# A change to a kernel

A Trainium2 kernel in Tile. Each change is traced through the code before it is run; then its result is given, and at the end why.

## The inputs

From the reference program:

~~~python
D_MODEL = 1024
BATCH = 1
SEQ = 512
DEPTH = 2
RET_HEAD_DIM = 128
RET_WIDTH = D_MODEL // 2
RET_HEADS = RET_WIDTH // RET_HEAD_DIM
HGRN_HEAD_DIM = 128
HGRN_WIDTH = D_MODEL - RET_WIDTH
HGRN_HEADS = HGRN_WIDTH // HGRN_HEAD_DIM
MIX_WIDTH = RET_WIDTH + HGRN_WIDTH
IN_WIDTHS = [RET_WIDTH] * 4 + [HGRN_WIDTH] * 5
IN_COLS = sum(IN_WIDTHS)
RET_CHUNK = 128
HGRN_CHUNK = 64
ROPE_BASE = 10000.0
N_EXPERTS = 16
CAPACITY_FACTOR = 2
EXPERT_FF = 1024
NORM_EPS = 1e-6
kernel_name = "hymba_style_retention_hgrn2_expert_choice_encoder"
_drawn_inputs = setup_inputs
def setup_inputs(seed: int = 0) -> dict:
    key = jax.random.key(seed)
    ks = jax.random.split(key, 14)
    f32 = jnp.float32
    x = jax.random.normal(ks[0], (BATCH, SEQ, D_MODEL), f32)
    norm1_g = 1.0 + 0.02 * jax.random.normal(ks[1], (DEPTH, D_MODEL), f32)
    w_in = jax.random.normal(ks[2], (DEPTH, D_MODEL, IN_COLS), f32) * D_MODEL ** -0.5
    ret_norm_g = 1.0 + 0.02 * jax.random.normal(ks[3], (DEPTH, RET_WIDTH), f32)
    hgrn_norm_g = 1.0 + 0.02 * jax.random.normal(ks[4], (DEPTH, HGRN_WIDTH), f32)
    w_out = jax.random.normal(ks[5], (DEPTH, MIX_WIDTH, D_MODEL), f32) * MIX_WIDTH ** -0.5
    lower_bounds = 0.1 * jax.random.normal(ks[6], (DEPTH, HGRN_WIDTH), f32)
    norm2_g = 1.0 + 0.02 * jax.random.normal(ks[7], (DEPTH, D_MODEL), f32)
    w_router = jax.random.normal(ks[8], (DEPTH, D_MODEL, N_EXPERTS), f32) * D_MODEL ** -0.5
    w_gate = jax.random.normal(ks[9], (DEPTH, N_EXPERTS, D_MODEL, EXPERT_FF), f32) * D_MODEL ** -0.5
    w_up = jax.random.normal(ks[10], (DEPTH, N_EXPERTS, D_MODEL, EXPERT_FF), f32) * D_MODEL ** -0.5
    w_down = jax.random.normal(ks[11], (DEPTH, N_EXPERTS, EXPERT_FF, D_MODEL), f32) * EXPERT_FF ** -0.5
    final_norm_g = 1.0 + 0.02 * jax.random.normal(ks[12], (D_MODEL,), f32)
    return {"x": x, "norm1_g": norm1_g, "w_in": w_in, "ret_norm_g": ret_norm_g,
            "hgrn_norm_g": hgrn_norm_g, "w_out": w_out, "lower_bounds": lower_bounds,
            "norm2_g": norm2_g, "w_router": w_router, "w_gate": w_gate, "w_up": w_up,
            "w_down": w_down, "final_norm_g": final_norm_g}
def setup_inputs(seed=0):
    import zlib
    import numpy as np
    out = dict(_drawn_inputs(seed))
    spreads = {}
    factors = {'ret_norm_g': 8.966,
     'hgrn_norm_g': 8.664,
     'lower_bounds': 7.022,
     'final_norm_g': 8.324,
     'norm2_g': 4.857}
    for name, (base, spread) in spreads.items():
        noise = np.random.default_rng([zlib.crc32(name.encode()), seed]).standard_normal(out[name].shape)
        drawn = base * np.exp(spread * noise) if base else spread * noise
        out[name] = __import__('jax').numpy.asarray(drawn.astype(out[name].dtype))
    for name, factor in factors.items():
        out[name] = (out[name] * factor).astype(out[name].dtype)
    return out
~~~

## The kernel

This version passes the check below. Parts that the changes do not touch are left out, as marked.

~~~python
from collections import deque
from contextlib import ExitStack
import numpy as np
import concourse.bass as bass
import concourse.tile as tile
from concourse import mybir
F32 = mybir.dt.float32
F32R = mybir.dt.float32r
BF = mybir.dt.bfloat16
U8 = mybir.dt.uint8
AF = mybir.ActivationFunctionType
OP = mybir.AluOpType
P = 128
S = 512
D = 1024
NT = S // P
ND = D // P
NH = 4
DEPTH = 2
NE = 16
CAP = 64
EPS = 1e-6
LEVELS = (2, 4, 8, 16, 32, 64)
N_SLOTS = 22
PIECES = ((0, 512), (512, 256), (768, 256))
# ... lines 26 to 56 left out
class Kernel:
    def __init__(self, ctx, tc, a, out, depth=DEPTH, dump=None):
        self.tc, self.nc, self.a, self.out = tc, tc.nc, a, out
        self.depth, self.dump = depth, dump or {}
        pool = lambda name, bufs, **k: ctx.enter_context(tc.tile_pool(name=name, bufs=bufs, **k))
# ... lines 62 to 64 left out
        self.t4 = pool("t4", 6)
# ... lines 66 to 74 left out
    def slot(self, shape, dt=F32):
        if not self.free:
            raise MemoryError(f"no slot: {[t.name for _, t in self.owner.values()]} {list(self.loaded)}")
        i = self.free.popleft()
        self.n += 1
        t = self.sp.tile([P] + list(shape), dt, tag=f"s{i}", name=f"s{i}_{self.n}")
        self.owner[id(t)] = (i, t)
        return t
    def put(self, *tiles):
        for t in tiles:
            i, _ = self.owner.pop(id(t))
            self.free.append(i)
    def tmp2(self, dt=F32, shape=(512,)):
        self.n += 1
        return self.t2.tile([P] + list(shape), dt, tag="t2", name=f"t2_{self.n}")
    def tmp4(self, shape=(1024,), dt=F32):
        self.n += 1
        return self.t4.tile([P] + list(shape), dt, tag="t4", name=f"t4_{self.n}")
    def small(self, shape, dt=F32, tag=None, bufs=None):
        self.n += 1
        tag = tag or "sm" + "x".join(map(str, shape))
        return self.sm.tile([P] + list(shape), dt, tag=tag, name=f"sm_{self.n}", bufs=bufs)
    def pj(self):
        self.n += 1
        return self.ps.tile([P, 512], F32, tag="pj", name=f"pj_{self.n}", bufs=4)
    def pb(self):
        self.n += 1
        return self.ps.tile([P, 512], F32, tag="pb", name=f"pb_{self.n}", bufs=4)
# ... lines 103 to 139 left out
    def pump(self, until=None, ahead=99, kinds=None):
        while self.wq:
            if until is None:
                if not self.free or self.early() >= self.EARLY or kinds and self.wq[0][0][0] not in kinds or \
                        sum(1 for k in self.loaded if not kinds or k[0] in kinds) >= ahead:
                    return
            key = self.wq[0][0]
            self.load(*self.wq.popleft())
            if key == until:
                return
    def load(self, key, src, shape):
        t = self.slot(shape)
        for i, part in enumerate(src if isinstance(src, list) else [src]):
            dst = t[:, i] if isinstance(src, list) else t
            self.nc.sync.dma_start(dst if len(part.shape) > 2 or isinstance(src, list) else dst.rearrange("p k c -> p (k c)"), part)
        self.loaded[key] = t
    def early(self):
        return sum(1 for k in self.loaded if k[1] > self.layer)
    def take(self, key):
        if key not in self.loaded:
            self.pump(until=key)
        return self.loaded.pop(key)
    def consts(self):
        nc, a, cp = self.nc, self.a, self.cp
        self.rows = self.tmp2(shape=(P,))[:16]
        nc.sync.dma_start(self.rows, a["norm1_g"].rearrange("l (h p) -> (l h) p", p=P))
        self.ident = cp.tile([P, P], F32, name="ident")
        nc.sync.dma_start(self.ident, a["ident"])
        self.eps = cp.tile([P, 1], F32, name="eps")
        nc.vector.memset(self.eps, EPS)
        self.root()
        self.pick = cp.tile([P, 2, NH + 32], F32, name="pick")
        nc.vector.memset(self.pick, 0.0)
        for i, x in enumerate((1.0, 0.25)):
            nc.vector.memset(self.pick[:, i, NH:NH + 1], x)
    def norm_gain(self):
        nc = self.nc
        pt = self.pb()
        nc.tensor.transpose(pt[:, :16], self.rows, self.ident[:16, :16])
        self.cols1 = self.cp.tile([P, 16], F32, name="cols1")
        nc.vector.tensor_copy(self.cols1, pt[:, :16])
    def const_rows(self):
        self.rows = self.tmp2(shape=(P,))[:24]
        for i, nm in enumerate(("ret_norm_g", "hgrn_norm_g", "lower_bounds")):
            self.nc.sync.dma_start(self.rows[8 * i:8 * i + 8], self.a[nm].rearrange("l (h p) -> (l h) p", p=P))
        self.rows2 = self.tmp2(shape=(2 * P,))[:8]
        self.nc.sync.dma_start(self.rows2, self.a["norm2_g"].rearrange("l (j p) -> (l j) p", p=2 * P))
    def more_consts(self):
        nc, a, cp = self.nc, self.a, self.cp
        q = nc.gpsimd
        pt = self.pb()
        nc.tensor.transpose(pt[:, :24], self.rows, self.ident[:24, :24])
        for i in range(2):
            nc.tensor.transpose(pt[:, 24 + 8 * i:32 + 8 * i], self.rows2[:, self.apart(0, i)], self.ident[:8, :8])
        self.cols = cp.tile([P, 40], F32, name="cols")
        nc.vector.tensor_copy(self.cols[:, :24], pt[:, :24])
        nc.vector.tensor_copy(self.cols[:, 24:].rearrange("p (j two) -> p two j", two=2),
                              pt[:, 24:40].rearrange("p (two j) -> p two j", two=2))
        self.lmask = cp.tile([P, len(LEVELS), P], U8, name="lmask")
        lm = self.tmp4([len(LEVELS), P])
        q.dma_start(lm, a["lmask"])
        nc.gpsimd.tensor_copy(self.lmask, lm)
        for nm, shape in (("slots", [CAP]), ("sel", [NH + 1 + NT]), ("two", [P]), ("fold", [NE]), ("dec_k", [NH, 2])):
            t = cp.tile([P] + shape, F32, name=nm)
            setattr(self, nm, t)
            q.dma_start(t, a[nm])
        turns = self.tmp2(shape=(P + 2,))
        nc.gpsimd.memset(turns, 0.0)
        nc.gpsimd.memset(self.view(turns, 1, [[2, P // 2 + 1]]), 1.0)
        self.parity = cp.tile([P, P + 2], F32R, name="parity")
        nc.gpsimd.tensor_copy(self.parity, turns)
        self.selR = cp.tile([P, NH + 1], F32R, name="selR")
        nc.gpsimd.tensor_copy(self.selR, self.sel[:, :NH + 1])
        u = self.tmp2(shape=(P,))
        q.dma_start(u, a["upto"])
        self.upto, self.all = cp.tile([P, P], BF, name="upto"), cp.tile([P, P], BF, name="all")
        nc.gpsimd.tensor_copy(self.upto, u)
        nc.gpsimd.memset(self.all, 1.0)
        self.lower_bound()
    def lower_bound(self):
        nc, cp = self.nc, self.cp
        lb = cp.tile([P, 8, 4], F32, name="lbwork")
        l0, l1 = self.cols[:, 16:20], self.cols[:, 20:24]
        v = nc.vector
        v.tensor_tensor(lb[:, 0], l0, l1, op=OP.max)
        v.tensor_tensor(lb[:, 1], l0, lb[:, 0], op=OP.subtract)
        v.tensor_tensor(lb[:, 2], l1, lb[:, 0], op=OP.subtract)
        nc.scalar.activation(lb[:, 1:3], lb[:, 1:3], AF.Exp)
        v.tensor_tensor(lb[:, 3], lb[:, 1], lb[:, 2], op=OP.add)
# ... lines 229 to 231 left out
        v.tensor_tensor(lb[:, 5], lb[:, 1], lb[:, 2], op=OP.add)
        v.tensor_tensor(lb[:, 6], lb[:, 5], lb[:, 1], op=OP.subtract)
        v.tensor_scalar(lb[:, 7], lb[:, 6], -1.0, 1.0, op0=OP.mult, op1=OP.add)
        self.lb, self.omlb = lb[:, 6], lb[:, 7]
    @staticmethod
    def apart(lo, k):
        at = lo + k // 2 * 2 * P + k % 2
        return slice(at, at + 2 * P - 1, 2)
    def view(self, t, off, dims):
        return bass.AP(tensor=t.tensor, offset=t.offset + off, ap=[list(t.ap[0])] + [list(d) for d in dims])
    def squares(self, tt, part, lo, n, engine):
        nc = self.nc
        hv, s = self.h[tt // 2][:, tt % 2, lo:lo + n], self.ss[:, part, tt:tt + 1]
        junk = self.tmp2(BF)[:, :n]
        if engine is nc.scalar:
            nc.scalar.activation(junk, hv, AF.Square, accum_out=s)
        else:
            nc.vector.scalar_tensor_tensor(junk, hv, 1.0, hv, op0=OP.mult, op1=OP.mult, accum_out=s)
    def new_squares(self):
        self.ss = self.small([3, NT], tag="ss", bufs=2)
    def root(self):
        self.nc.scalar.activation(self.small([1], tag="root", bufs=1), self.eps, AF.Sqrt)
    def idle(self, n):
        pt, x = self.pb(), self.picked[0][0].rearrange("p t c -> p (t c)")
        for _ in range(n):
            self.nc.tensor.matmul(pt, lhsT=x[:, :P], rhs=x[:, :512], start=True, stop=True)
    def rstd(self, a, b):
        r = self.small([NT], tag="r")[:, a:b]
        for _ in self.rstd_steps(a, b, r):
            pass
        return r
    def rstd_steps(self, a, b, out):
        nc, v = self.nc, self.nc.vector
        w = self.small([3, NT], tag="rstd")[:, :, a:b]
        v.scalar_tensor_tensor(w[:, 0], self.ss[:, 0, a:b], D * EPS, self.ss[:, 1, a:b], op0=OP.add, op1=OP.add)
        nc.scalar.activation(w[:, 1], w[:, 0], AF.Sqrt, scale=1.0 / D)
        yield
        v.reciprocal(w[:, 1], w[:, 1])
        v.tensor_tensor(w[:, 2], w[:, 1], w[:, 1], op=OP.mult)
        v.scalar_tensor_tensor(w[:, 2], w[:, 2], -0.5 / D, w[:, 0], op0=OP.mult, op1=OP.mult)
        v.scalar_tensor_tensor(out, w[:, 2], 1.5, w[:, 1], op0=OP.add, op1=OP.mult)
    def load_h(self, src):
        self.h = [self.slot([2, D]) for _ in range(2)]
        for tt in range(NT):
            self.nc.sync.dma_start(self.h[tt // 2][:, tt % 2], src[:, tt])
    def begin(self, l):
        self.mix_layer, self.nsplit, self.parts, self.wo = l, 0, {}, {}
        self.turned = {}
    def turn_in(self, ks, banks):
        for tt in range(NT):
            for k, pt in zip(ks, banks):
                self.nc.tensor.transpose(pt[:, tt * P:(tt + 1) * P], self.h[tt // 2][:, tt % 2, k * P:(k + 1) * P],
                                         self.ident)
        self.turned.update(zip(ks, banks))
    def gain1(self, k):
        return self.cols1[:, 8 * self.mix_layer + k:8 * self.mix_layer + k + 1]
    def evacuate_turned(self, k, x, engine):
        if engine is self.nc.scalar:
            engine.activation(x, self.turned[k], AF.Copy, scale=self.gain1(k))
        else:
            engine.tensor_scalar(x, self.turned[k], self.gain1(k), None, op0=OP.mult)
        self.turned[k] = (x,)
    def norm1(self, l):
        nc, v = self.nc, self.nc.vector
        if l == 0:
            self.begin(0)
            self.new_squares()
            self.norm_gain()
            banks = [self.pj() for _ in range(4)] + [self.pb() for _ in range(4)]
            self.turn_in(range(ND), banks)
            for tt in range(NT):
                self.squares(tt, 0, 0, 512, nc.scalar)
                self.squares(tt, 1, 512, 512, v)
        r = self.rstd(0, NT)
        if l > 0:
            self.evacuate_turned(6, self.xg[:, 2], v)
            for t in self.h:
                nc.gpsimd.dma_start(self.hd[:, 2 * self.h.index(t):2 * self.h.index(t) + 2], t)
        self.put(*self.h)
        if l > 0:
            self.split(0)
        self.evacuate_turned(0, self.tmp2(), nc.scalar)
        if l == 0:
            self.split(0)
        pr = self.pj()
        for tt in range(NT):
            nc.tensor.matmul(pr[:, tt * P:(tt + 1) * P], lhsT=r[:, tt:tt + 1].to_broadcast([P, P]), rhs=self.ident,
                             start=True, stop=True)
        rb = self.tmp2()
# ... lines 321 to 323 left out
        for k in range(ND):
            H, L = self.xH[k // 4][:, k % 4], self.xL[k // 4][:, k % 4]
            t = self.turned.pop(k)
            if k % 2 == 0:
                pair = self.tmp4([2, S])
            x = pair[:, k % 2]
            if isinstance(t, tuple):
# ... lines 331 to 334 left out
            if k == 0:
                nc.scalar.activation(rb, pr, AF.Copy)
                v.tensor_tensor(L, x, H, op=OP.subtract)
                if l > 0:
                    self.evacuate_turned(7, self.xg[:, 3], v)
                continue
            if late:
                v.tensor_tensor(*late, op=OP.subtract)
                late = None
            if k % 2:
                nc.gpsimd.tensor_tensor(L, x, H, op=OP.subtract)
            else:
                late = L, x, H
# ... lines 348 to 351 left out
    WAITS, RATE = (1, 1, 2), 0.7
    EARLY = 5
    COSTS = (1.2, 1.3, 0.65, 1.9)
    BUDGET = (1.0, 1.2, 1.0, 0.9, 2.2, 1.3)
    GROUPS = (4, 5, 6, 7, 0, 1, 2, 3, 8)
    def split(self, upto):
        nc = self.nc
        while self.nsplit <= min(upto, 4 * len(self.GROUPS) - 1):
            i = self.nsplit
            self.nsplit += 1
# ... lines 362 to 367 left out
            nc.scalar.activation(wh, src, AF.Copy)
            e = nc.gpsimd if self.GROUPS[i // 4] in (7, 2) and i % 2 or i == 0 else nc.vector
            e.tensor_tensor(low, src, wh, op=OP.subtract)
            self.parts[i] = part
            if jj:
                self.put(self.raw)
    def proj(self, n, natural, evacuate):
        nc = self.nc
        pg = [self.pj() for _ in range(4)]
        for q in range(4):
            self.split(4 * n + q + 1)
            part = self.parts.pop(4 * n + q)
            wh, low = part[:, 0], part[:, 1]
            order = [(c, k2) for k2 in range(2) for c in range(4)] if n == 0 and q < 3 else \
                [(c, k2) for c in range(4) for k2 in range(2)]
            for i, (c, k2) in enumerate(order):
                cs = slice(c * P, (c + 1) * P)
                k = 2 * q + k2
                H, L = wh[:, k2], low[:, k2]
# ... lines 387 to 389 left out
                else:
                    ops = ((H[:, cs], xh), (L[:, cs], xh), (H[:, cs], xl))
                for m, (lhsT, rhs) in enumerate(ops):
                    nc.tensor.matmul(pg[c], lhsT=lhsT, rhs=rhs, start=(k == 0 and m == 0), stop=(k == ND - 1 and m == 2))
                if k == ND - 1:
                    evacuate(c, pg[c])
# ... lines 396 to 399 left out
    def forget(self, l, d, c, ps):
        nc = self.nc
        F, K = self.F[c // 2][:, c % 2, d], self.K[c // 2][:, c % 2, d]
        nc.scalar.activation(F, ps, AF.Sigmoid)
        nc.scalar.activation(K, ps, AF.Sigmoid, scale=-1.0)
        if l > 0:
            lb, om = self.lb[:, c:c + 1], self.omlb[:, c:c + 1]
            nc.vector.tensor_scalar(F, F, om, lb, op0=OP.mult, op1=OP.add)
            nc.vector.tensor_scalar(K, K, om, None, op0=OP.mult)
    def silu_q(self, c, ps):
        nc = self.nc
        if c == 0:
            self.q = self.slot([NH, S])
        sg = self.tmp2()
        nc.scalar.activation(sg, ps, AF.Sigmoid)
        nc.vector.scalar_tensor_tensor(self.q[:, c], ps, P ** -0.5, sg, op0=OP.mult, op1=OP.mult)
    def copy_out(self, name, c, ps):
        if c == 0:
            setattr(self, name, self.slot([NT, 512]))
        self.nc.scalar.activation(getattr(self, name)[:, c], ps, AF.Copy)
    def gate_out(self, name, row, c, ps):
        nc = self.nc
        if c == 0:
            setattr(self, name, self.slot([NH, S]))
        sg = self.tmp2()
        nc.scalar.activation(sg, ps, AF.Sigmoid)
        nc.vector.scalar_tensor_tensor(getattr(self, name)[:, c], ps, self.cols[:, row + c:row + c + 1], sg,
                                       op0=OP.mult, op1=OP.mult)
    def rotate(self, name, c, ps):
        nc = self.nc
        if c == 0:
            setattr(self, name, self.slot([NH, S]))
        dst = getattr(self, name)[:, c]
        sw = self.tmp2()
        nc.scalar.activation(sw[0:64], ps[64:128], AF.Copy)
        nc.scalar.activation(sw[64:128], ps[0:64], AF.Copy)
        nc.vector.tensor_tensor(dst, ps, self.rope[:, 0], op=OP.mult)
        nc.gpsimd.tensor_tensor(sw, sw, self.rope[:, 1], op=OP.mult)
        self.add_late(dst, sw)
    def add_late(self, *sums):
        if self.left:
            dst, x = self.left
            self.nc.vector.tensor_tensor(dst, dst, x, op=OP.add)
        self.left = sums
    def level_keys(self, kt, k0, m):
        kv = kt.rearrange("p (j two i) -> p j two i", two=2, i=m)
        for e in range(2):
            src = k0[:, 1 - e].rearrange("p (j two i) -> p j two i", two=2, i=m)[:, :, e]
            self.nc.scalar.activation(kv[:, :, e], src, AF.Copy)
        return kt
    def hgrn_pair(self, hp):
        nc, v = self.nc, self.nc.vector
        heads = (2 * hp, 2 * hp + 1)
        F, K = self.F[hp], self.K[hp]
        Q = self.slot([2, 2, S])
# ... lines 455 to 481 left out
        X = {}
# ... lines 483 to 515 left out
        W = {}
# ... lines 517 to 554 left out
    def tile_outputs(self, W, val, c, AT, qb, qf):
        nc = self.nc
        po = self.pb()
        for b in range(NT):
            ops = [(val[:, b, c * P:(c + 1) * P], AT[:, b])]
            if b > 0:
                ops.append((W[3][:, b - 1], qf[:, (b - 1) * P:b * P]))
            if b < NT - 1:
                ops.append((W[2][:, b], qb[:, b * P:(b + 1) * P]))
            for i, (lhsT, rhs) in enumerate(ops):
                nc.tensor.matmul(po[:, b * P:(b + 1) * P], lhsT=lhsT, rhs=rhs, start=(i == 0), stop=(i == len(ops) - 1))
        return po
    def hgrn(self):
        for hp in range(2):
            yield from self.hgrn_pair(hp)
        self.put(self.q, self.v2)
# ... lines 571 to 592 left out
    def row(self, r):
        pt = self.pb()
        col = self.selR[:, r:r + 1].to_broadcast([P, P])
        for x in self.rH, self.rL:
            self.nc.tensor.matmul(pt, lhsT=col, rhs=x, start=(x is self.rH), stop=(x is self.rL))
        return pt
    def retention(self):
# ... lines 600 to 605 left out
        W, X, AT = {}, {}, {}
        def keys(c):
            sc, pk = self.pb().rearrange("p (b t) -> p b t", b=NT), self.pb().rearrange("p (b t) -> p b t", b=NT)
            X[c] = self.slot([4, 3, P])
            W[c], AT[c] = [X[c][:, i] for i in range(4)], self.tmp2(shape=(NT, P))
            for b in range(NT):
                bs = slice(b * P, (b + 1) * P)
                nc.tensor.transpose(pk[:, b], self.rk[:, c, bs], self.ident)
                nc.tensor.matmul(sc[:, b], lhsT=self.rk[:, c, bs], rhs=self.rq[:, c, bs], start=True, stop=True)
            for d in range(2):
                nc.scalar.activation(W[c][d], pk[:, 1 - d:4 - d], AF.Copy, scale=self.dec_k[:, c, 1 - d:2 - d])
            nc.vector.tensor_tensor(AT[c], sc, dec_in[:, c, None].to_broadcast([P, NT, P]), op=OP.mult)
        def states(c):
            g = float((1.0 - 2.0 ** (-5.0 - c)) ** P)
            self.states(W[c], self.rv, c, lambda d, b: g)
            q = self.rq[:, c].rearrange("p (b t) -> p b t", b=NT)
            for d in range(2):
                nc.gpsimd.tensor_tensor(W[c][d], q[:, d:d + 3], dec_q[:, c, 1 - d, None].to_broadcast([P, 3, P]),
                                        op=OP.mult)
        def out(c):
            zb, zf = (W[c][d].rearrange("p b t -> p (b t)") for d in range(2))
            po = self.tile_outputs(W[c], self.rv, c, AT[c], zb, zf)
            nc.scalar.activation(self.ro[:, c], po, AF.Copy)
            self.rsq[c] = AT[c].rearrange("p b t -> p (b t)")
            nc.scalar.activation(self.rsq[c], po, AF.Square)
            self.put(X[c])
        for c in range(NH):
            sq = self.hsq if c == 0 else self.tmp2()
            nc.gpsimd.tensor_tensor(sq, self.oh[:, c], self.oh[:, c], op=OP.mult)
            if c > 0:
                nc.gpsimd.tensor_tensor(self.hsq, self.hsq, sq, op=OP.add)
        for c in range(NH + 1):
            if c < NH:
# ... lines 639 to 647 left out
    def mixed(self, k, x):
        for H, L, i in zip(self.mH, self.mL, (0, 2 * P)):
            yield H[:, k], L[:, k], x[:, i:i + 2 * P]
    def norms(self):
# ... lines 652 to 654 left out
        for c in range(NH):
# ... lines 656 to 658 left out
            for H, L, x in self.mixed(c, o):
                nc.scalar.activation(H, x, AF.Copy)
                nc.gpsimd.tensor_tensor(L, x, H, op=OP.subtract)
            yield 1.3
        self.put(self.ro, self.rg)
# ... lines 664 to 667 left out
    def mix_out(self, row, c, ps):
        nc = self.nc
        o = self.oh[:, c]
        sg, w = self.tmp2(), self.tmp2()
        nc.scalar.activation(sg, ps, AF.Sigmoid)
        nc.vector.scalar_tensor_tensor(w, ps, self.cols[:, row + c:row + c + 1], sg, op0=OP.mult, op1=OP.mult)
        nc.vector.tensor_tensor(o, o, w, op=OP.mult)
        for i in (c - 1, c) if c == NH - 1 else (c - 1,):
            if i >= 0:
                for H, L, x in self.mixed(NH + i, self.oh[:, i]):
                    nc.scalar.activation(H, x, AF.Copy)
                    nc.vector.tensor_tensor(L, x, H, op=OP.subtract)
    def wout_split(self, l):
        nc = self.nc
        for f in range(2):
            for j in range(2):
                raw = self.take(("out", l, f, j))
                wh, low = self.slot([4, 512], F32R), self.slot([4, 512], F32R)
                for i in range(2):
                    part = slice(2 * i, 2 * i + 2)
                    nc.scalar.activation(wh[:, part], raw[:, part], AF.Copy)
                    (nc.vector if i or f > j else nc.gpsimd).tensor_tensor(low[:, part], raw[:, part], wh[:, part], op=OP.subtract)
                    yield 0.6
                self.put(raw)
                self.wo[f, j] = (wh, low)
    def lead(self, gen, side=None, budget=0.0):
        credit = 0.0
        for _ in gen:
            self.pump(ahead=2, kinds=("in", "out"))
            credit += budget
            while side is not None and credit > 0.0:
                cost = next(side, None)
                if cost is None:
                    break
                credit -= cost
    def mixer(self, l):
        nc = self.nc
        self.norm1(l)
        self.rope = self.tmp4([2, S])
        nc.sync.dma_start(self.rope, self.a["rope"])
        if l == 0:
            self.const_rows()
        self.lead(self.proj(0, False, self.silu_q))
        if l == 0:
            self.more_consts()
        self.F = [self.slot([2, 2, S]) for _ in range(2)]
        self.K = [self.slot([2, 2, S]) for _ in range(2)]
        for n, d in ((1, 1), (2, 0)):
            self.lead(self.proj(n, False, lambda c, ps: self.forget(l, d, c, ps)))
        self.oh = None
        self.hsq = self.t2.tile([P, S], F32, name=f"hsq{l}", tag="tn", bufs=1)
        hg = self.hgrn()
        B = self.BUDGET
        self.lead(self.proj(3, True, lambda c, ps: self.copy_out("v2", c, ps)), hg, B[0])
        self.left = ()
        for n, nm in ((4, "rq"), (5, "rk")):
            self.lead(self.proj(n, False, lambda c, ps: self.rotate(nm, c, ps)), hg, B[n - 3])
        self.add_late()
        self.lead(self.proj(6, True, lambda c, ps: self.copy_out("rv", c, ps)), hg, B[3])
        wo = self.wout_split(l)
        def eighth():
            yield from hg
            yield from self.retention()
            for _ in range(4):
                yield next(wo)
        side = eighth()
        self.lead(self.proj(7, False, lambda c, ps: self.gate_out("rg", 4 * l, c, ps)), side, B[4])
        for _ in side:
            pass
        def ninth():
            yield from self.norms()
            yield from wo
        side = ninth()
        self.lead(self.proj(8, False, lambda c, ps: self.mix_out(8 + 4 * l, c, ps)), side, B[5])
        for _ in side:
            pass
# ... lines 744 to 748 left out
    def output(self, l):
        nc = self.nc
        mH, mL = self.mH, self.mL
        self.new_squares()
        self.ra = self.small([NT, 1 + NE], tag="ra", bufs=1)
        self.affN = self.ra[:, :, 1:]
        self.aff = self.t2.tile([P, S], F32, tag="tn", name=f"rows{l}", bufs=1)[:NE]
        self.picked = {}
        best = self.small([2 * CAP + P], tag="best", bufs=1)[:NE]
        self.best = best[:, :CAP + P], best[:, CAP + P:]
        work, self.later, self.hT = deque(), deque(), {}
        def step(credit):
            while work and next(work[0], True):
                work.popleft()
            while self.later and credit > 0.0:
                cost = self.search()
                if cost is None:
                    self.later.popleft()
                else:
                    credit -= cost
            return min(credit, 0.0)
        credit = 0.0
        for tt, f in [(tt, f) for tt in range(NT) for f in range(2)]:
            ts, fs = slice(tt % 2 * P, (tt % 2 + 1) * P), slice(f * 512, (f + 1) * 512)
            po = self.pj()
            for k in range(ND):
                H, L = (w[:, k % 4] for w in self.wo[f, k // 4])
                xh, xl = (m[tt // 2][:, k, ts] for m in (mH, mL))
                for i, (x, w) in enumerate(((xh, H), (xh, L), (xl, H))):
                    nc.tensor.matmul(po, lhsT=x, rhs=w, start=(k == 0 and i == 0), stop=(k == ND - 1 and i == 2))
                if k > 0:
                    credit = step(credit + (self.RATE if k < 7 else 0))
                if tt == NT - 1 and k % 4 == 3:
                    self.put(*self.wo[f, k // 4])
                    self.pump()
            if f and tt % 2:
                self.put(mH[tt // 2], mL[tt // 2])
                self.pump()
            hv = self.h[tt // 2][:, tt % 2, fs]
            nc.vector.tensor_tensor(hv, hv, po, op=OP.add)
            self.squares(tt, f, f * 512, 512, nc.scalar)
            if tt == NT - 1 and f == 0:
                self.parted(0)
            if tt == NT - 1 and f:
                self.idle(8)
            work.append(self.turn(tt, f))
            if f:
                work.append(self.affinity(tt))
        while work or self.later:
            step(0.6)
    def turn(self, tt, f):
        nc = self.nc
        if tt not in self.hT:
            self.hT[tt] = self.tmp4([ND, P])
        pt = self.pb()
        for k in range(4):
            nc.tensor.transpose(pt[:, k * P:(k + 1) * P],
                                self.h[tt // 2][:, tt % 2, self.apart(4 * f * P, k)], self.ident)
        nc.scalar.activation(self.hT[tt][:, 4 * f:4 * f + 4], pt.rearrange("p (k t) -> p k t", k=4), AF.Copy)
        yield
    def router_weights(self, l):
        nc = self.nc
        self.g2 = self.cols[:, 24 + 8 * l:32 + 8 * l]
        raw = self.tmp2(shape=(ND, NE))
        nc.gpsimd.dma_start(raw.rearrange("p (j k) e -> p j (k e)", k=2),
                            self.a["w_router"][l].rearrange("(j p k) e -> p j (k e)", p=P, k=2))
        self.wr = self.small([ND, 32], tag="wr", bufs=1)
        nc.gpsimd.memset(self.wr, 0.0)
        nc.gpsimd.tensor_tensor(self.wr[:, :, :NE], raw, self.g2[:, :, None].to_broadcast([P, ND, NE]), op=OP.mult)
    def affinity(self, tt):
        nc, v = self.nc, self.nc.vector
        r = self.ra[:, tt, 0:1]
        last = tt == NT - 1
        for _ in self.rstd_steps(tt, tt + 1, r):
            if last:
                nc.scalar.activation(self.small([1], tag="root", bufs=1), self.eps, AF.Exp)
                self.search()
            for _ in range(0 if last else self.WAITS[0]):
                yield
        pt = self.pb()[:, :P]
        for k in range(ND):
            g = k % 4
            nc.tensor.matmul(pt[32 * g:32 * g + 32], lhsT=self.wr[:, k], rhs=self.hT[tt][:, k], start=(k < 4), stop=(k >= 4))
        lt = self.tmp2(shape=(P,))
        if last:
            v.tensor_copy(lt, pt)
        else:
            nc.scalar.activation(lt, pt, AF.Copy)
        if tt < NT - 1:
            yield
        pl = self.pb()[:, :NE]
        nc.tensor.matmul(pl, lhsT=lt, rhs=self.fold, start=True, stop=True)
        if last:
            self.idle(6)
            self.search()
        mx = self.small([2], tag="mx")
        v.tensor_reduce(mx[:, 0:1], pl, axis=mybir.AxisListType.X, op=OP.max)
        v.tensor_scalar(mx[:, 0:1], mx[:, 0:1], r, -1.0, op0=OP.mult, op1=OP.mult)
        a = self.affN[:, tt]
        nc.scalar.activation(a, pl, AF.Exp, scale=r, bias=mx[:, 0:1], accum_out=mx[:, 1:2])
        if last:
            self.search()
        else:
            self.root()
            for _ in range(self.WAITS[1]):
                yield
        v.reciprocal(mx[:, 1:2], mx[:, 1:2])
        v.tensor_scalar(a, a, mx[:, 1:2], None, op0=OP.mult)
        if last:
            self.search()
        for _ in range(0 if last else self.WAITS[2]):
            yield
        pt = self.pb()[:NE, :P]
        nc.tensor.transpose(pt, a, self.ident)
        if last:
            self.idle(16)
        best = self.best
        if tt == 2:
            nc.scalar.activation(best[0][:, CAP:], pt, AF.Copy)
        if tt == 3:
            self.later.append(self.largest(best[0][:, :CAP], pt))
            yield
        nc.scalar.activation(self.aff[:, tt * P:(tt + 1) * P], pt, AF.Copy)
        if tt == 1:
            self.later.append(self.largest(best[0][:, :CAP], self.aff[:, :2 * P]))
        elif tt == 2:
            self.later.append(self.largest(best[1], best[0]))
    def search(self):
        return next(self.later[0], None) if self.later else None
    def largest(self, dst, src):
        v = self.nc.vector
        w = self.tmp2()[:NE, :src.shape[1]]
        for i in range(CAP // 8):
            m8 = dst[:, 8 * i:8 * i + 8]
            v.max(m8, src)
            if i < CAP // 8 - 1:
                v.match_replace(w, m8, src, -1.0)
            src = w
            yield 0.25 + src.shape[1] / 400
    def select(self, l):
        nc, v = self.nc, self.nc.vector
        best = self.best
        a, b = best[1], best[0][:, :CAP]
        last = self.small([1], tag="last", bufs=1)[:NE]
        v.tensor_tensor(a, a, self.view(b, CAP - 1, [[-1, CAP]]), op=OP.max)
        v.tensor_reduce(last, a, axis=mybir.AxisListType.X, op=OP.min)
        pt = self.pb()[:, :NE]
        nc.tensor.transpose(pt, last.to_broadcast([NE, P]), self.ident[:NE, :NE])
        G = self.small([2, NT, NE], BF, tag="G", bufs=1)
        edge = pt[:, None, :].to_broadcast([P, NT, NE])
        v.tensor_tensor(G[:, 0], self.affN, edge, op=OP.is_gt)
        v.tensor_tensor(G[:, 1], self.affN, edge, op=OP.is_equal)
        pc = self.pb()[:, :2 * NT * NE].rearrange("p (a t e) -> p a t e", a=2, t=NT)
        mm = lambda o, w, x, start=False, stop=False: nc.tensor.matmul(o, lhsT=w, rhs=x, start=start, stop=stop)
        mm(pc, self.upto, G, start=True)
        for t in range(NT - 1):
            mm(pc[:, :, t + 1:], self.all, G[:, :, t, None].to_broadcast([P, 2, NT - 1 - t, NE]))
        for t in range(NT):
            mm(pc[:, 1], self.all, G[:, 0, t, None].to_broadcast([P, NT, NE]), stop=(t == NT - 1))
        self.idle(4)
        pos = self.small([2, NT, NE], tag="posN", bufs=1)
        v.tensor_tensor(pos, G, pc, op=OP.mult)
        self.posN = pos[:, 0]
        v.scalar_tensor_tensor(self.posN, pos[:, 0], -1.0, pos[:, 1], op0=OP.add, op1=OP.add)
    def parted(self, u):
        H, L = (self.tmp4([NT, 2 * P], dt=F32R) for _ in range(2))
        for i, h in enumerate(self.h):
            x, ts = h[:, :, u * 2 * P:(u + 1) * 2 * P], slice(2 * i, 2 * i + 2)
            self.nc.scalar.activation(H[:, ts], x, AF.Copy)
            self.nc.vector.tensor_tensor(L[:, ts], x, H[:, ts], op=OP.subtract)
        self.picked[u] = H, L
    def gather(self, g):
        nc, v = self.nc, self.nc.vector
        oh = self.tmp4([NT, 2 * P], dt=F32R)
        self.oh[g] = oh
        for tt in range(NT):
            v.tensor_tensor(oh[:, tt].rearrange("p (e c) -> p e c", c=CAP), self.slots[:, None, :].to_broadcast([P, 4, CAP]),
                            self.posN[:, tt, 4 * g:4 * g + 4, None].to_broadcast([P, 4, CAP]), op=OP.is_equal)
        yield
        if g > 0:
            for u in range(2):
                self.parted(u)
                yield
            self.put(self.xe)
            self.xe = self.slot([ND, 2 * P])
        xe = self.xe
        for u in range(4):
            for ks in ((0,), (1,)) if u == g == 0 else ((2 * u, 2 * u + 1),):
                pt = self.pb()[:, :len(ks) * 2 * P].rearrange("p (k c) -> p k c", c=2 * P)
                for i, k in enumerate(ks):
                    for tt in range(NT):
                        for x in self.picked[u]:
                            nc.tensor.matmul(pt[:, i], lhsT=x[:, tt, k % 2::2], rhs=oh[:, tt], start=(tt == 0 and x is self.picked[u][0]),
                                             stop=(tt == NT - 1 and x is self.picked[u][1]))
                for i, k in enumerate(ks):
                    nc.scalar.activation(xe[:, k], pt[:, i], AF.Copy, scale=self.g2[:, k:k + 1])
                if k == 1 and g == 0:
                    self.parted(1)
                if k % 2 and u < 2:
                    self.parted(u + 2)
                yield
    def factors(self, q):
        nc = self.nc
        pg = self.pb()[:, :2]
        oh = self.oh[q // 2].bitcast(F32)
        for e in range(2):
# ... lines 955 to 962 left out
    def where(self, q):
        nc = self.nc
        pt = self.pb()
        oh = self.oh[q // 2].bitcast(F32)
        for tt in range(NT):
            nc.tensor.transpose(pt[:, tt * P:(tt + 1) * P], oh[:, tt, q % 2 * P:q % 2 * P + P], self.ident)
        ohT = self.tmp2(F32R)
        nc.scalar.activation(ohT, pt, AF.Copy)
        return ohT
    def expert_pair(self, l, q, gather, before):
        nc, v = self.nc, self.nc.vector
        final = q == NE // 2 - 1
        at = q % 2 * P
        pg = [self.pj() for _ in range(4)]
        for j in range(4):
            apart = q == j == 0
            for i in range(4 if apart else 2):
                n = i % 2
                nm = ("w_gate", "w_up")[n]
                if apart:
                    W = [self.take((nm, l, -1, i // 2))]
                    ks = [(i // 2, [W[0][:, e] for e in range(2)])]
                else:
                    W = [self.take((nm, l, 2 * q + e, j)) for e in range(2)]
                    ks = [(2 * j + k2, [w[:, k2] for w in W]) for k2 in range(2)]
                for k, w in ks:
                    for f in range(2):
                        for e in range(2):
                            nc.tensor.matmul(pg[n + 2 * f][e * CAP:(e + 1) * CAP], lhsT=self.xe[:, k, at + e * CAP:at + (e + 1) * CAP],
                                             rhs=w[e][:, f * 512:(f + 1) * 512], start=(k == 0), stop=(k == ND - 1))
                self.put(*W)
                if q == 1 and j == n == 0:
                    self.acc = [self.slot([2, D]) for _ in range(2)]
                self.pump()
                if q == n == 0 and (j > 0 or i > 0):
                    next(self.first, None)
            if j < 1 + q % 2:
# ... lines 1000 to 1005 left out
            if j > 0:
                next(gather, None)
        hid = self.tmp4()
        for f in range(2):
            hv = hid[:, f * 512:(f + 1) * 512]
# ... lines 1011 to 1014 left out
        for _ in gather:
            pass
        for _ in before:
            pass
        if final:
            self.put(self.xe)
            self.pump()
        hT = self.tmp4([ND, P])
        for f in range(2):
            pt = self.pb()
            for k in range(4):
                cols = slice((4 * f + k) * P, (4 * f + k + 1) * P) if final else self.apart(4 * f * P, k)
                nc.tensor.transpose(pt[:, k * P:(k + 1) * P], hid[:, cols], self.ident)
            nc.scalar.activation(hT[:, 4 * f:4 * f + 4], pt.rearrange("p (k c) -> p k c", k=4), AF.Copy)
        yH, yL = [], []
        def weigh(lo, n, py):
            if lo == 0:
                yH.append(self.tmp4(dt=F32R))
                yL.append(self.tmp4(dt=F32R))
            cs = slice(lo, lo + n)
            nc.scalar.activation(yH[0][:, cs], py, AF.Copy, scale=gate)
            v.scalar_tensor_tensor(yL[0][:, cs], py, gate, yH[0][:, cs], op0=OP.mult, op1=OP.subtract)
        def spread(tt, lo, n):
            cs = slice(lo, lo + n)
            pc = self.pb()[:, :n]
            for y in yH[0], yL[0]:
                nc.tensor.matmul(pc, lhsT=ohT[:, tt * P:(tt + 1) * P], rhs=y[:, cs], start=(y is yH[0]), stop=(y is yL[0]))
            dst = (self.h if q >= NE // 2 - 2 else self.acc)[tt // 2][:, tt % 2, cs]
            if q == 0:
                nc.scalar.activation(dst, pc, AF.Copy)
            else:
                v.tensor_tensor(dst, dst, pc, op=OP.add)
        def rest():
            for tt in range(NT):
                for f in range(2):
                    spread(tt, f * 512, 512)
                    yield
        if final:
            last = l == self.depth - 1
            if last:
                self.final_gain()
            else:
# ... lines 1057 to 1060 left out
            for i, (lo, n) in enumerate(PIECES):
                py = self.pb()[:, :n]
                m = 1024 // n
                for j in range(ND // m):
                    W = self.take(("w_down", l, i, j))
                    for k2 in range(m):
                        k = m * j + k2
                        for e in range(2):
                            nc.tensor.matmul(py[e * CAP:(e + 1) * CAP], lhsT=hT[:, k, e * CAP:(e + 1) * CAP],
                                             rhs=W[:, e, k2], start=(k == 0), stop=(k == ND - 1))
                    self.put(W)
                    self.pump()
                    if i > 0 and j == 0:
                        for tt in range(NT):
                            spread(tt, *PIECES[i - 1])
                            self.squares(tt, i - 1, *PIECES[i - 1], nc.scalar)
                            if last and i == 1:
                                nc.gpsimd.tensor_tensor(self.ys[tt // 2][:, tt % 2, :PIECES[0][1]], self.h[tt // 2][:, tt % 2, :PIECES[0][1]],
                                                        self.gf[:, :PIECES[0][1]], op=OP.mult)
                weigh(lo, n, py)
            v.tensor_tensor(self.ss[:, 0], self.ss[:, 0], self.ss[:, 1], op=OP.add)
            if not last:
                self.turn_pieces(1)
            pc = [self.pb()[:, :n] for _ in range(NT)]
            for y in yH[0], yL[0]:
                for tt in range(NT):
                    nc.tensor.matmul(pc[tt], lhsT=ohT[:, tt * P:(tt + 1) * P], rhs=y[:, lo:], start=(y is yH[0]), stop=(y is yL[0]))
            for tt in range(NT):
                dst = self.h[tt // 2][:, tt % 2, lo:]
                v.tensor_tensor(dst, dst, pc[tt], op=OP.add)
                self.squares(tt, 1, lo, n, nc.scalar if tt < NT - 1 else v)
            if not last:
                self.turn_pieces(0)
                self.turn_pieces(2)
            return iter(())
        py = [self.pb() for _ in range(2)]
        for j in range(4):
            W = [self.take(("w_down", l, 2 * q + e, j)) for e in range(2)]
            for k2 in range(2):
                k = 2 * j + k2
                for f in range(2):
                    for e in range(2):
                        nc.tensor.matmul(py[f][e * CAP:(e + 1) * CAP], lhsT=hT[:, k, e * CAP:(e + 1) * CAP],
                                         rhs=W[e][:, k2, f * 512:(f + 1) * 512], start=(k == 0), stop=(k == ND - 1))
            self.put(*W)
            self.pump()
        if q == NE // 2 - 2:
            for tt in range(NT):
                hv = self.h[tt // 2][:, tt % 2]
                nc.gpsimd.tensor_tensor(hv, hv, self.acc[tt // 2][:, tt % 2], op=OP.add)
            self.put(*self.acc)
            self.pump()
        for f in range(2):
            weigh(f * 512, 512, py[f])
        return rest()
    def turn_pieces(self, i):
        lo, n = PIECES[i]
        ks = range(lo // P, (lo + n) // P)
        self.turn_in(ks, [(self.pj if i else self.pb)() for k in ks])
        if i == 1:
            for k in ks:
                self.evacuate_turned(k, self.xg[:, k % 4], self.nc.scalar)
    def ffn(self, l):
        self.select(l)
        self.oh = {}
        self.first = self.gather(0)
        for _ in range(3):
            next(self.first)
        rest = iter(())
        n = NE // 2
        for q in range(n):
            rest = self.expert_pair(l, q, self.gather(q // 2 + 1) if q % 2 and q + 1 < n else iter(()), rest)
    def final_gain(self):
        self.gf = self.slot([2, D])[:, 0]
        row = self.a["final_norm_g"]
        self.nc.gpsimd.dma_start(self.gf, bass.AP(tensor=row.tensor, offset=row.offset, ap=[[0, P], [1, D]]))
        self.ys = [self.slot([2, D]) for _ in range(2)]
    def final(self):
        nc = self.nc
        out = self.out.rearrange("b (t p) d -> p (b t) d", p=P)
        n = PIECES[0][1]
        for b in range(0, NT, 2):
            r = self.rstd(b, b + 2)
            for tt in (b, b + 1):
                y, h = self.ys[tt // 2][:, tt % 2], self.h[tt // 2][:, tt % 2]
                rt = r[:, tt - b:tt - b + 1]
                nc.scalar.activation(y[:, :n], y[:, :n], AF.Copy, scale=rt)
                nc.vector.scalar_tensor_tensor(y[:, n:], h[:, n:], rt, self.gf[:, n:], op0=OP.mult, op1=OP.mult)
                nc.sync.dma_start(out[:, tt], y)
    def body(self):
        self.plan()
        self.xv = self.a["x"].rearrange("b (t p) d -> p (b t) d", p=P)
        self.hd = self.dp.tile([S, D], F32, name="hd").rearrange("(t p) d -> p t d", p=P)
# ... lines 1154 to 1156 left out
        for l in range(self.depth):
            self.layer = l
            self.mixer(l)
            if "mix" in self.dump and l == self.depth - 1:
                self.final_gain()
                for tt in range(NT):
                    nc = self.nc
                    nc.gpsimd.tensor_tensor(self.ys[tt // 2][:, tt % 2, :512], self.h[tt // 2][:, tt % 2, :512],
                                            self.gf[:, :512], op=OP.mult)
                break
            self.ffn(l)
        self.final()
_INS = ["x", "norm1_g", "w_in", "ret_norm_g", "hgrn_norm_g", "w_out", "lower_bounds", "norm2_g", "w_router",
        "w_gate", "w_up", "w_down", "final_norm_g"]
def body(tc, a, out, **kw):
    with ExitStack() as ctx:
        k = Kernel(ctx, tc, a, out, **kw)
        ctx.enter_context(tc.manual_schedule())
        k.body()
def kernel(**inputs):
    import concourse.bacc as bacc
    from concourse.bass_utils import run_bass_kernel_spmd
    nc = bacc.Bacc("TRN2", target_bir_lowering=False, num_devices=1, dynamic_dma_scratch_size=4096)
    host = {n: np.ascontiguousarray(inputs[n]) for n in _INS}
    host.update(shape_constants())
    arrays, aps = {}, {}
    for n, v in host.items():
        arrays[f"in_{n}_dram"] = v
        aps[n] = nc.dram_tensor(f"in_{n}_dram", v.shape, mybir.dt.from_np(v.dtype), kind="ExternalInput").ap()
    out = nc.dram_tensor("out_0_dram", (1, S, D), F32, kind="ExternalOutput").ap()
# ... lines 1187 to 1191 left out
~~~

## The check

Each version is built for the chip and then run in the instruction-level simulator with its race detector on. The run must end, and the outputs must be finite and agree with the reference within bounds. A version can fail by a data race, a semaphore race, a deadlock, NaN or inf, wrong values, a read of memory that it has not written, or a refusal by the build. The simulator fills memory that was never written with NaN and refuses most reads of bytes that still belong to an earlier tile. Tile gives a tile its slot at its first write; tiles of one tag take their slots in the order in which the code first writes them, while other ready work may be reordered; a deadlock over slots is found when the kernel is built. The race detector takes semaphore waits and drains, with what follows from them, as order. Queue order serves between TensorE's matmuls and transposes, except in the row-tile case below; on another engine it does not order a compute instruction's write after an earlier compute instruction's read, whatever the distance. It also counts as data races, when nothing orders them, two engines on one PSUM bank and 32-partition quadrant, reads included; two matmuls from different row tiles of one tiling mode into one bank and quadrant; and two Pool instructions in which different Q7 cores both read or both write the same 16 partitions, the cores being counted from each operand's start partition. A wait on an engine's compute instruction covers its earlier compute instructions. Most reads of SBUF or PSUM bytes last written under another tensor's name are refused, padding included.

## Change 1, to the kernel above

~~~diff
--- before.py
+++ after.py
@@ -277,11 +277,11 @@
     def begin(self, l):
         self.mix_layer, self.nsplit, self.parts, self.wo = l, 0, {}, {}
         self.turned = {}
-    def turn_in(self, ks, banks):
-        for tt in range(NT):
-            for k, pt in zip(ks, banks):
-                self.nc.tensor.transpose(pt[:, tt * P:(tt + 1) * P], self.h[tt // 2][:, tt % 2, k * P:(k + 1) * P],
-                                         self.ident)
+    def turn_in(self, ks, banks, by_bank=False):
+        order = [(tt, i) for tt in range(NT) for i in range(len(ks))]
+        for tt, i in sorted(order, key=lambda x: x[1]) if by_bank else order:
+            self.nc.tensor.transpose(banks[i][:, tt * P:(tt + 1) * P],
+                                     self.h[tt // 2][:, tt % 2, ks[i] * P:(ks[i] + 1) * P], self.ident)
         self.turned.update(zip(ks, banks))
     def gain1(self, k):
         return self.cols1[:, 8 * self.mix_layer + k:8 * self.mix_layer + k + 1]
@@ -770,6 +770,8 @@
         credit = 0.0
         for tt, f in [(tt, f) for tt in range(NT) for f in range(2)]:
             ts, fs = slice(tt % 2 * P, (tt % 2 + 1) * P), slice(f * 512, (f + 1) * 512)
+            if tt == NT - 1 and f == 0:
+                self.parted(0, (0,))
             po = self.pj()
             for k in range(ND):
                 H, L = (w[:, k % 4] for w in self.wo[f, k // 4])
@@ -788,9 +790,9 @@
             nc.vector.tensor_tensor(hv, hv, po, op=OP.add)
             self.squares(tt, f, f * 512, 512, nc.scalar)
             if tt == NT - 1 and f == 0:
-                self.parted(0)
+                self.parted(0, (1,))
             if tt == NT - 1 and f:
-                self.idle(8)
+                self.idle(4)
             work.append(self.turn(tt, f))
             if f:
                 work.append(self.affinity(tt))
@@ -839,7 +841,7 @@
         pl = self.pb()[:, :NE]
         nc.tensor.matmul(pl, lhsT=lt, rhs=self.fold, start=True, stop=True)
         if last:
-            self.idle(6)
+            self.idle(4)
             self.search()
         mx = self.small([2], tag="mx")
         v.tensor_reduce(mx[:, 0:1], pl, axis=mybir.AxisListType.X, op=OP.max)
@@ -861,7 +863,7 @@
         pt = self.pb()[:NE, :P]
         nc.tensor.transpose(pt, a, self.ident)
         if last:
-            self.idle(16)
+            self.idle(15)
         best = self.best
         if tt == 2:
             nc.scalar.activation(best[0][:, CAP:], pt, AF.Copy)
@@ -905,18 +907,19 @@
             mm(pc[:, :, t + 1:], self.all, G[:, :, t, None].to_broadcast([P, 2, NT - 1 - t, NE]))
         for t in range(NT):
             mm(pc[:, 1], self.all, G[:, 0, t, None].to_broadcast([P, NT, NE]), stop=(t == NT - 1))
-        self.idle(4)
+        self.idle(2)
         pos = self.small([2, NT, NE], tag="posN", bufs=1)
         v.tensor_tensor(pos, G, pc, op=OP.mult)
         self.posN = pos[:, 0]
         v.scalar_tensor_tensor(self.posN, pos[:, 0], -1.0, pos[:, 1], op0=OP.add, op1=OP.add)
-    def parted(self, u):
-        H, L = (self.tmp4([NT, 2 * P], dt=F32R) for _ in range(2))
-        for i, h in enumerate(self.h):
-            x, ts = h[:, :, u * 2 * P:(u + 1) * 2 * P], slice(2 * i, 2 * i + 2)
+    def parted(self, u, tiles=(0, 1)):
+        if u not in self.picked:
+            self.picked[u] = [self.tmp4([NT, 2 * P], dt=F32R) for _ in range(2)]
+        H, L = self.picked[u]
+        for i in tiles:
+            x, ts = self.h[i][:, :, u * 2 * P:(u + 1) * 2 * P], slice(2 * i, 2 * i + 2)
             self.nc.scalar.activation(H[:, ts], x, AF.Copy)
             self.nc.vector.tensor_tensor(L[:, ts], x, H[:, ts], op=OP.subtract)
-        self.picked[u] = H, L
     def gather(self, g):
         nc, v = self.nc, self.nc.vector
         oh = self.tmp4([NT, 2 * P], dt=F32R)
@@ -1081,16 +1084,17 @@
             v.tensor_tensor(self.ss[:, 0], self.ss[:, 0], self.ss[:, 1], op=OP.add)
             if not last:
                 self.turn_pieces(1)
-            pc = [self.pb()[:, :n] for _ in range(NT)]
+            pc = [self.pj()[:, :n] for _ in range(NT)]
             for y in yH[0], yL[0]:
                 for tt in range(NT):
                     nc.tensor.matmul(pc[tt], lhsT=ohT[:, tt * P:(tt + 1) * P], rhs=y[:, lo:], start=(y is yH[0]), stop=(y is yL[0]))
+            if not last:
+                self.turn_pieces(0)
             for tt in range(NT):
                 dst = self.h[tt // 2][:, tt % 2, lo:]
                 v.tensor_tensor(dst, dst, pc[tt], op=OP.add)
                 self.squares(tt, 1, lo, n, nc.scalar if tt < NT - 1 else v)
             if not last:
-                self.turn_pieces(0)
                 self.turn_pieces(2)
             return iter(())
         py = [self.pb() for _ in range(2)]
@@ -1116,7 +1120,7 @@
     def turn_pieces(self, i):
         lo, n = PIECES[i]
         ks = range(lo // P, (lo + n) // P)
-        self.turn_in(ks, [(self.pj if i else self.pb)() for k in ks])
+        self.turn_in(ks, [(self.pj if i == 2 else self.pb)() for k in ks], by_bank=i == 0)
         if i == 1:
             for k in ks:
                 self.evacuate_turned(k, self.xg[:, k % 4], self.nc.scalar)
~~~

### Trace

1. The hunks in order.
- `turn_in`: gains `by_bank`, which changes the order of transposes into the PSUM banks of `banks`.
- `output`: `self.parted(0, (0,))` now comes before the `tt == 3, f == 0` matmuls, and `self.parted(0, (1,))` after them. Tag `t4`, 6 buffers, and `self.h`.
- `idle` counts: 8 to 4, 6 to 4, 16 to 15 and 4 to 2. Tag `pb`.
- `parted`: allocates `t4` tiles only when `u not in self.picked`, and takes a list of h tiles.
- Final pair: `pc` moves from `pb` to `pj`, and `turn_pieces(0)` moves ahead of the adds.
- `turn_pieces`: piece 1 moves from `pj` to `pb`, and piece 0 uses `by_bank`.

2. `turn_in`. `order` holds `(tt, i)` with tt outermost, as before. `sorted(..., key=lambda x: x[1])` is stable, so with `by_bank` bank 0 gets tt = 0..3, then bank 1, up to bank 3. `ks` is a range and can be indexed. Each transpose writes its own 128 columns once and nothing accumulates, so the order leaves the data alone. All operands start at partition 0 with 128 rows, so there is one row tile. Closed by `banks[i][:, tt * P:(tt + 1) * P]`.

3. Early `parted(0, (0,))`: are its bytes of h final? It reads `self.h[0][:, :, 0:256]`, which is tt = 0 and 1, columns 0 to 255. These were last written by `nc.vector.tensor_tensor(hv, hv, po, op=OP.add)` at (0,0) and (1,0), both emitted earlier. The second call reads `h[1]` after the (3,0) add. `self.picked = {}` stands at the top of `output`, so u = 0 allocates on the first call and reuses the same pair on the second. Both halves are written by the time `idle(4)` reads `x[:, :512]`, which is tiles 0 and 1 only.

4. Does the earlier call change the order of first writes in `t4`? `turn(2, 0)` is appended after (2,0) and runs in a step of (2,1), so hT[2] comes first. `turn(3, 0)` is appended after (3,0). The order stays hT0, hT1, hT2, H0, L0, hT3. No change.

5. The `idle` counts. Each call takes one `pb` tile and writes it n times, and nobody reads it. All n stay positive. Closed by `for _ in range(n)`.

6. The final pair with l = 0, PSUM. `turn_pieces(1)` takes two `pb` tiles for k = 4 and 5, and `evacuate_turned` on ScalarE reads them at once. h columns 512 to 767 were completed by `spread(tt, *PIECES[i - 1])` at i = 2. `pc` takes four `pj` tiles; the earlier `pj` users are `pg`, whose reading lines (1011 to 1014) are left out but precede this. `turn_pieces(0)` takes four `pb` tiles. The earlier `pb` tenants are the spread tiles (read by adds), `py` (read by `weigh`) and k = 4 and 5 (evacuated), and all those readers are emitted before.
The transposes read columns 0 to 511, while the later adds write columns 768 to 1023, so there is no overlap. `turn_pieces(2)` takes two `pj` tiles after the four adds have read `pc`. This part closes. The final layer takes only `pc` from `pj`, which also closes.

7. `parted` in `gather`: does every call still get fresh tiles? The old body ran `H, L = (self.tmp4(...) for _ in range(2))` on every call and ended with `self.picked[u] = H, L`. The new body allocates only under `if u not in self.picked:`. `self.picked` is emptied only in `output`, once per layer. Nothing printed deletes a key.

8. Run the gathers. `ffn` passes `self.gather(q // 2 + 1) if q % 2 and q + 1 < n`, so q = 1, 3 and 5 run gather(1), gather(2) and gather(3). For g > 0 the code does `for u in range(2): self.parted(u)`. In the old code that made new copies, since the first ones had been recycled. In the new code, at g = 1, u = 0, the key exists from `output`, so ScalarE and VectorE write again into the very tiles H0 and L0. u = 1 does the same with H1 and L1, and `self.parted(u + 2)` with the pairs for 2 and 3. All eight tiles are accessed up to gather(3).

9. Does the pool hold that? `self.t4 = pool("t4", 6)` and `tmp4` gives every tile the one tag `t4`, so there are 6 slots. In layer 0 the first writes run:
- H0, L0 (in `output`), then hT3, which dies after affinity(3).
- oh[0] in gather(0), read later by `where` through `self.oh[q // 2]`.
- at g = 0, u = 0, k = 1: `if k == 1 and g == 0: self.parted(1)` writes H1, L1.
- in the same trip `if k % 2 and u < 2: self.parted(u + 2)` writes H2, L2.

Live at H2: H0, L0, oh[0], H1, L1, which is five, so H2 takes the sixth slot. L2 needs a seventh.

10. Which of the six can free a slot before L2's first write? A tile is released only after all of its accessors. H0, L0, H1 and L1 have accessors in gather(1), gather(2) and gather(3), all emitted after L2. H2 has its own reads in this gather, at u = 2, and later ones. Could oh[0] be freed? Its matmuls for u = 1, 2 and 3 of this gather come after L2, and u = 2 itself needs L2 as an operand, so oh[0] cannot go first either. No slot can be freed.

11. Could the writes in gather(1) be reordered ahead of L2 to free H0? H0's rewrite must follow the reads of H0 in gather(0), and gather(1)'s reads of `picked[2]` need L2. Tiles of one tag are first written in code order, and gather(1) allocates its own oh from `t4` after L2, so its matmuls cannot run before L2 has a slot. H0's last reader therefore lies behind L2, and L2 waits for one of those slots: a cycle.

12. In the passing code each re-parted pair was a new tile, so after u = 0 of gather(0) the tiles H0 and L0 had no more readers except idle calls already emitted, and their slots went to H2 and L2. The count of six was fitted to that rotation, which agrees with the constant.

13. Other uses: `self.picked[u]` is now a list instead of a tuple; `for x in self.picked[u]` and `x is self.picked[u][0]` work on either. No build error arises from that.

14. Weighing. The PSUM rearrangement, the early h read and the idle counts close. The cached pairs make seven simultaneously held tiles on a six-slot tag, on every schedule, already in layer 0's first gather. Stale or foreign bytes would need the slots to be handed on while later accessors remain, which the release rule excludes. The forecast is that slot allocation for L2 waits on releases behind it, and the build reports the deadlock.

Verdict before the run: it deadlocks (chance of passing: 3 in 100).

### Result

The version deadlocked.

~~~text
DeadlockException: Deadlock detected!
Tile t4_389_2821 (needed by I-2823, InstTensorTensor from kernel.py::922) is waiting for a slot of tag 't4' of pool 't4' (bufs=6); all of that tag's slots are held by t4_338_2539, t4_339_2540, t4_383_2789, t4_386_2814, t4_387_2815, t4_388_2820.
Tile s4_404_2918 (needed by I-2919, InstDMACopy from kernel.py::154) is waiting for a slot of tag 's4' of pool 'slots' (bufs=1); all of that tag's slots are held by s4_297_2255.
If the tiles on a line above must be live at the same time, raise bufs= for their tag or give some of them another tag.
  line 1191, in kernel: with tile.TileContext(nc) as tc:
~~~

## Trying a fix

Step 10 found it: t4_389_2821 is L2, at the subtract of line 922; t4_338 and t4_339 are H0, L0, t4_383 is oh[0], t4_386 and t4_387 are H1, L1, t4_388 is H2. Only the split call's second half may reuse a pair.

~~~diff
--- before.py
+++ after.py
@@ -914,5 +914,5 @@
         v.scalar_tensor_tensor(self.posN, pos[:, 0], -1.0, pos[:, 1], op0=OP.add, op1=OP.add)
     def parted(self, u, tiles=(0, 1)):
-        if u not in self.picked:
+        if 0 in tiles:
             self.picked[u] = [self.tmp4([NT, 2 * P], dt=F32R) for _ in range(2)]
         H, L = self.picked[u]
~~~

Calls with the default tiles and the early (0,) call now take a fresh pair; only (1,) completes the existing one. H0 and L0 thus lose their readers after gather(0)'s first trips and free slots for H2 and L2, as in the passing version. The early pair adds no t4 tile and keeps the first-write order. The remaining risk is the moved PSUM banks and transposes of the final pair, which the deadlock hid; their readers all precede reuse. Chance of passing: 90 in 100.

The patched version passed the check.

The pass confirms that pairs made new on each full call fit the six `t4` slots, and that the early `parted(0, (0,))` builds and agrees with them; the patched version was not run on a chip. The patch cures the fault and gives up no line of the change but the cache test. The forecast's "their readers all precede reuse" guessed, for `pg`, at left-out lines. No hunk was tested alone.

## Why change 1 failed

The rule, from Tile's slot behaviour and the message, is that a slot is freed only after all its tile's accessors. Before the change, `H, L = (self.tmp4([NT, 2 * P], dt=F32R) for _ in range(2))` with `self.picked[u] = H, L` made new tiles on every call, so H0 and L0 ended with `gather(0)`'s u = 0 matmuls, ahead of L2. The wait for `s4` is likely a follow-on.

On a chip. The build stops while the instructions are being ordered, so no program exists and nothing reaches a chip.

The trace in hindsight. The forecast before the first run was right, and by the real cause. Steps 7 to 11 decided it; the count of step 9 is the one that the run bore out.

One clause of step 12 is unsupported: "their slots went to H2 and L2". By step 9's own count H0, L0, oh[0], H1 and L1 make five, so a sixth slot was open to H2; only one of H2 and L2 had to have a slot that H0 or L0 gave up. The forecast of the try repeats this loosely.

Step 6 rested partly on the left-out reading lines of `pg`. The patched version keeps that rearrangement of `pb` and `pj`, the `by_bank` order, the lower `idle` counts and the early `parted(0, (0,))`, so the check accepts them together. No second fault showed.

To carry over. When a change caches tiles that were allocated anew on each call from a rotating tag, find each cached tile's last accessor over all later calls. Count the tiles held at every first write of that tag against its `bufs`.
